# A change to a kernel

A Trainium2 kernel in raw Bass. Each change is traced through the code before it is run; then its result is given, and at the end why.

## The inputs

From the reference program:

~~~python
D_MODEL = 1024
BATCH = 1
SEQ = 256
DEPTH = 2
N_MIXERS = 2
SB_HEADS = 16
SB_HEAD_DIM = D_MODEL // SB_HEADS
Q_BLOCK = 128
RET_HEADS = 8
RET_QK_DIM = D_MODEL // RET_HEADS
RET_V_DIM = 2 * RET_QK_DIM
RET_CHUNK = 128
ROPE_BASE = 10000.0
N_EXPERTS = 16
N_GROUPS = 4
EXPERTS_PER_GROUP = N_EXPERTS // N_GROUPS
TOP_K = 2
D_EXPERT = D_MODEL // 2
N_SB = (DEPTH + 1) // 2
N_RET = DEPTH // 2
DEEPNORM_ALPHA = (2 * DEPTH) ** 0.25
DEEPNORM_BETA = (8 * DEPTH) ** -0.25
LN_EPS = 1e-5
DEPTH_2 = 1
SSM_WIDTH = D_MODEL // 2
SSM_GROUP = 16
SSM_GROUPS = SSM_WIDTH // SSM_GROUP
SSM_STATE = 64
DT_MIN = 1e-3
DT_MAX = 1e-1
ATTN_HEADS = 8
ATTN_KV_HEADS = 2
HEAD_DIM = 64
ATTN_WIDTH = ATTN_HEADS * HEAD_DIM
IDX_HEADS = 8
IDX_DIM = 32
TOPK_MAX = 256
ROPE_THETA = 10000.0
NEG_BIG = -1e30
PEER_HEADS = 8
PEER_KEYS = 128
PEER_EXPERTS = PEER_KEYS * PEER_KEYS
PEER_KEY_DIM = 128
PEER_TOPK = 16
PEER_CHUNK = 128
NORM_EPS = 1e-6
IN_WIDTH = sum(IN_SPLITS)
_drawn_inputs = setup_inputs
def setup_inputs(seed=0):
    out = dict(first_inputs(seed))
    for name, value in second_inputs(seed + 1).items():
        if name != "x":
            out[name + "_2"] = value
    return out
def setup_inputs(seed=0):
    import zlib
    import numpy as np
    out = dict(_drawn_inputs(seed))
    spreads = {}
    factors = {'ret_gn_g': 2.8,
     'a_re_2': 200.0,
     'norm_f_g_2': 22.945,
     'a_im_2': 30.376,
     'log_dt_2': 30.824,
     'b_re_2': 37.92,
     'b_im_2': 37.152,
     'c_re_2': 35.232,
     'c_im_2': 38.168}
    for name, (base, spread) in spreads.items():
        noise = np.random.default_rng([zlib.crc32(name.encode()), seed]).standard_normal(out[name].shape)
        drawn = base * np.exp(spread * noise) if base else spread * noise
        out[name] = __import__('jax').numpy.asarray(drawn.astype(out[name].dtype))
    for name, factor in factors.items():
        out[name] = (out[name] * factor).astype(out[name].dtype)
    return out
~~~

## The kernel

This version passes the check below. Parts that the changes do not touch are left out, as marked.

~~~python
from contextlib import ExitStack
import concourse.bass as bass
import numpy as np
from concourse import mybir
from concourse.alu_op_type import AluOpType as ALU
F32 = mybir.dt.float32
BF16 = mybir.dt.bfloat16
I32 = mybir.dt.int32
F32R = mybir.dt.float32r
U32 = mybir.dt.uint32
ACT = mybir.ActivationFunctionType
AX = mybir.AxisListType
P = 128
# ... lines 14 to 19 left out
RING = 4
# ... lines 21 to 40 left out
START = {}
# ... lines 42 to 45 left out
CHUNKS = _n
ROW = []
# ... lines 48 to 60 left out
SHORT = {START["in2"] + 3: KD * 136, START["w_glu"]: 4 * 512, START["peer_keys"]: 2048}
# ... lines 62 to 65 left out
class Core:
    def __init__(self, nc, ctx, inputs):
        self.nc = nc
        self.ctx = ctx
        self.A = inputs
        self.fetched = 0
        self.bank = ctx.enter_context(nc.psum_tensor("bank", [P, 8, 512], F32))
# ... lines 73 to 82 left out
        self.chunk_used = nc.alloc_semaphore("chunk_used")
# ... lines 84 to 87 left out
    def sb(self, name, shape, dt=F32):
        return self.ctx.enter_context(self.nc.sbuf_tensor(name, shape, dt))
# ... lines 90 to 108 left out
def fetch_chunks(sp, K, upto):
    upto = min(upto, CHUNKS)
    for n in range(K.fetched, upto):
        if n >= RING:
            sp.wait_ge(K.chunk_used, n - RING + 1)
        size = SHORT.get(n, CHUNK)
        sp.dma_start(K.ring[:, n % RING, 0:size], K.A["stream"][ROW[n], :, 0:size]).then_inc(K.landed[n % RING], 16)
    K.fetched = max(K.fetched, upto)
def wait_chunk(pe, K, n):
    pe.wait_ge(K.landed[n % RING], 16 * (n // RING + 1))
def token_product(pe, K, n, xT, banks, cols=COLS, kt=KD, start=True, stop=True):
    wait_chunk(pe, K, n)
    w = K.ring[:, n % RING, 0:kt * cols].rearrange("p (k c) -> p k c", k=kt)
    for tt in range(TT):
# ... lines 123 to 126 left out
class SplitProducts:
    Q = 4
    def __init__(self, K, scope, name, n0, x=None, x_done=False, w=None):
        split = lambda n, shape: scope.enter_context(K.nc.sbuf_tensor(f"{name}_{n}", [P] + shape, F32R))
        self.K, self.n0 = K, n0
# ... lines 132 to 134 left out
        self.hi_made, self.lo_made, self.used, self.x_high, self.x_low = (
            K.sem(f"{name}_{s}") for s in ("w_high", "w_low", "w_used", "x_high", "x_low"))
# ... lines 137 to 148 left out
    def high_quarter(self, act, n, q, by_columns):
        if q == 0:
            act.wait_ge(self.K.landed[n % RING], 16 * (n // RING + 1))
        done = self.Q * (n - self.n0) + q
        if done >= self.Q:
            act.wait_ge(self.used, done - self.Q + 1)
        act.activation(self.shaped(self.w_hi, q, by_columns), self.quarter(n, q, by_columns),
                       ACT.Copy).then_inc(self.hi_made, 1)
# ... lines 157 to 164 left out
    def feature_product(self, pe, n, bank0):
# ... lines 166 to 177 left out
        pe.sem_inc(self.K.chunk_used, 1)
    def token_quarter(self, pe, n, q, banks, x=None, part=0, start=True, stop=True):
        x_hi, x_lo = x or (self.x_hi, self.x_lo)
        pe.wait_ge(self.lo_made, self.Q * (n - self.n0) + q + 1)
        high, low = (self.shaped(w, q, False) for w in (self.w_hi, self.w_lo))
        for tt in range(TT):
# ... lines 184 to 188 left out
        last.then_inc(self.used, 1)
    def feature_step(self, pe, n, k, banks):
        if k == 0:
            pe.wait_ge(self.lo_made, self.Q * (n - self.n0 + 1))
        for q in range(self.Q):
# ... lines 194 to 198 left out
            if k == KD - 1:
                last.then_inc(self.used, 1)
    def retire(self, pe, n):
        pe.wait_ge(self.used, self.Q * (n - self.n0 + 1))
        pe.sem_inc(self.K.chunk_used, 1)
# ... lines 204 to 209 left out
    K.hT = sb("hT", [P, KD, T])
    K.mod = sb("mod", [P, 3 * D])
    K.ring = sb("ring", [P, RING, CHUNK])
    K.c_row = sb("c_row", [P, D])
    K.mods, K.mod_bias = sb("mods", [P, 4, MODS]), sb("mod_bias", [P, 4, MODS])
    K.ln_cols, K.cols = sb("ln_cols", [P, 2, 4, KD]), sb("cols", [P, 2, KD])
    K.router, K.router_b = sb("router", [P, KD, EXPERTS]), sb("router_b", [P, EXPERTS])
def split_buffers(K, scope):
    K.halves = scope.enter_context(K.nc.sbuf_tensor("halves", [P, 2, KD * T], F32R))
    K.x_hi, K.x_lo = (K.halves[:, i, :].rearrange("p (k t) -> p k t", k=KD) for i in range(2))
def weight_buffers(K, scope):
    with ExitStack() as chunks:
        K.early = chunks.enter_context(K.nc.sbuf_tensor("early", [P, 2, CHUNK], F32))
    K.w_hi, K.w_lo = (scope.enter_context(K.nc.sbuf_tensor(n, [P, 4, CHUNK // 4], F32R)) for n in ("w_hi", "w_lo"))
class Modulations:
    def __init__(self, K, scope, name, blocks, slots):
        self.K, self.blocks, self.slots = K, blocks, slots
        self.ring = scope.enter_context(K.nc.sbuf_tensor(f"{name}_mod_ring", [P, slots, D], F32))
        self.junk = K.mod[:, D:2 * D].bitcast(BF16).rearrange("p (b k) -> p b k", b=2)
        self.landed = [K.sem(f"{name}_mod_in{i}") for i in range(slots)]
        self.used = K.sem(f"{name}_mod_used")
    def fetch(self, sp, first, last):
        for b in range(first, last):
            if b >= self.slots:
                sp.wait_ge(self.used, b - self.slots + 1)
            row, p = self.blocks[b]
            sp.dma_start(self.ring[:, b % self.slots, :], self.K.A["ada_t"][row, p]).then_inc(self.landed[b % self.slots], 16)
    def fold(self, dve, first, last):
        c_wide = self.K.bank[:, 6:8, :].rearrange("p b c -> p (b c)")
        for b in range(first, last):
            row, p = self.blocks[b]
            dve.wait_ge(self.landed[b % self.slots], 16 * (b // self.slots + 1))
            if b >= 2:
                dve.wait_ge(self.used, b - 1)
            dve.tensor_tensor_reduce(out=self.junk[:, b % 2, :], in0=self.ring[:, b % self.slots, :], in1=c_wide, scale=1.0, scalar=0.0,
                                     op0=ALU.mult, op1=ALU.add, accum_out=self.K.mods[:, row, p:p + 1]).then_inc(self.used, 1)
# ... lines 246 to 251 left out
class GateRow:
    def __init__(self, K, name, row, banks):
        self.K, self.row, self.banks = K, row, banks
# ... lines 255 to 260 left out
    def scalar_diagonal(self, act, ks=range(KD)):
        act.wait_ge(self.column, 1)
        for k in ks:
            gate = self.K.mods[:, self.row, SPLIT_K + k:SPLIT_K + k + 1]
            act.activation(self.diag[:, k, :], self.K.ident, ACT.Copy, scale=gate).then_inc(self.diagonal, 1)
# ... lines 266 to 279 left out
    for tt in range(TT):
# ... lines 281 to 285 left out
def evacuate_turned(act, K, turned, evac):
    act.wait_ge(turned, 1)
    for b in range(4):
        act.activation(K.hT[:, 2 * b:2 * b + 2, :], K.bank[:, (6 + b) % 8, :].rearrange("p (k t) -> p k t", k=2),
                       ACT.Copy).then_inc(evac, 1)
# ... lines 291 to 296 left out
class LayerNorm:
    def __init__(self, K, scope, name, s, split=False, last=False, by_half=False, gated=False):
        self.K, self.s, self.split, self.last, self.by_half, self.gated = K, s, split, last, by_half, gated
# ... lines 300 to 306 left out
    def tensor_turn(self, pe, tt, occupied=0):
        occupy(pe, self.K, 6, occupied)
        for half in range(2):
# ... lines 310 to 318 left out
        K, mine = self.K, slice(tt * P, (tt + 1) * P)
# ... lines 320 to 332 left out
    def scalar_high(self, act, tt, half, ready, count):
        ks, mine = slice(4 * half, 4 * half + 4), slice(tt * P, (tt + 1) * P)
        act.wait_ge(ready, count)
        act.activation(self.K.x_hi[:, ks, mine], self.K.hT[:, ks, mine], ACT.Copy).then_inc(self.x_high, 1)
# ... lines 337 to 348 left out
        for half in range(2):
# ... lines 350 to 357 left out
        K, c, s, cols = self.K, self.c, self.s, slice(half * 512, (half + 1) * 512)
# ... lines 359 to 372 left out
        K, c, s = self.K, self.c, self.s
        dve.wait_ge(self.std_ready, tt + 1)
        c.do(dve.reciprocal(self.std[:, tt:tt + 1], self.std[:, tt:tt + 1]))
        for half in range(2):
# ... lines 377 to 380 left out
        K, c, mine = self.K, self.c, slice(tt * P, (tt + 1) * P)
# ... lines 382 to 391 left out
def affine_rows(sp, K, norm, g_row, b_row, rows_in):
    sp.dma_start(g_row, K.A["ln_g"][norm:norm + 1, :].to_broadcast([P, D])).then_inc(rows_in, 16)
    sp.dma_start(b_row, K.A["ln_b"][norm:norm + 1, :].to_broadcast([P, D])).then_inc(rows_in, 16)
def stick_breaking_stage(K):
# ... lines 396 to 399 left out
    with ExitStack() as stage:
# ... lines 401 to 412 left out
        with ExitStack() as scope, nc.Block() as block:
            products = SplitProducts(K, scope, "sb_in", n0, (K.x_hi, K.x_lo), True)
# ... lines 415 to 418 left out
            def _(sp):
                sp.dma_start(K.c_row[:], K.A["c_row"].to_broadcast([P, D])).then_inc(c_in, 16)
                sp.dma_start(K.mod_bias[:], K.A["ada_b"]).then_inc(small_in, 16)
# ... lines 422 to 429 left out
            def _(pool):
# ... lines 431 to 433 left out
                for k in range(KD):
                    pool.wait_ge(x_high, k + 1)
                    pool.tensor_tensor(K.x_lo[:, k, :], K.hT[:, k, :], K.x_hi[:, k, :].bitcast(F32), ALU.subtract).then_inc(x_low, 1)
# ... lines 437 to 461 left out
            def empty(eng, i, done):
# ... lines 463 to 467 left out
                for j in range(6):
# ... lines 469 to 477 left out
                    eng.wait_ge(K.chunk_used, n0 + j + 1)
# ... lines 479 to 494 left out
            def _(act):
                act.dma_start(K.consts[:], K.A["consts"]).then_inc(K.loaded, 16)
                act.dma_start(K.x[:], K.A["x_tokens"]).then_inc(K.loaded, 16)
                act.dma_start(K.ln_cols[:], K.A["ln_cols"]).then_inc(K.small_loaded, 16)
                act.dma_start(K.router[:], K.A["router_w"]).then_inc(K.small_loaded, 16)
                act.dma_start(K.router_b[:], K.A["router_b"].to_broadcast([P, EXPERTS])).then_inc(K.small_loaded, 16)
# ... lines 501 to 503 left out
                for b in range(4):
                    act.wait_ge(turned, 4 * (b + 1))
                    act.activation(K.hT[:, 2 * b:2 * b + 2, :], K.bank[:, b, :].rearrange("p (k t) -> p k t", k=2),
                                   ACT.Copy).then_inc(h_raw, 1)
                products.high(act, n0, True)
                act.wait_ge(bias_ready, 1)
                for k in range(KD):
                    act.wait_ge(mods.used, 2 * k + 2)
# ... lines 512 to 519 left out
                    act.activation(K.x_hi[:, k, :], K.hT[:, k, :], ACT.Copy).then_inc(x_high, 1)
# ... lines 521 to 532 left out
        z_made, z_abs, soft, sp_made, sp_masked, s_made, a_made, a_masked, o_made, o_done = (
            K.sem(f"sb_{s}") for s in ("z_made", "z_abs", "soft", "sp_made", "sp_masked", "s_made", "a_made",
                                       "a_masked", "o_made", "o_done"))
        act_chain = K.sem("sb_act")
        with nc.Block() as block:
# ... lines 538 to 546 left out
            def _(pe):
                for i in range(SB_HEADS + 4):
# ... lines 549 to 556 left out
                    if 0 <= h < SB_HEADS:
# ... lines 558 to 561 left out
                        pe.matmul(z[:, T:W], K.tri_neg, sp[:, T:W], start=False, stop=True,
                                  skip_group_check=True).then_inc(s_made, 1)
# ... lines 564 to 576 left out
            def _(dve):
                mods.fold(dve, FIRST + 5 * STEP, HEAD_MODS)
                for i in range(SB_HEADS + 5):
                    h = i - 1
                    if 0 <= h < SB_HEADS:
                        dve.wait_ge(soft, 2 * h + 2)
                        if h >= NB:
                            dve.wait_ge(s_made, h - NB + 1)
# ... lines 585 to 592 left out
            def _(act):
                for i in range(SB_HEADS + 2):
# ... lines 595 to 604 left out
                    if h >= 0:
                        act.wait_ge(s_made, h + 1)
# ... lines 607 to 623 left out
        with ExitStack() as scope, nc.Block() as block:
# ... lines 625 to 633 left out
            def _(pe):
                def product(tt, dh):
# ... lines 636 to 641 left out
                    if tt == TT - 1:
                        pe.wait_ge(norm.y_made, 2 * tt + dh + 1)
                        pe.sem_inc(K.chunk_used, 1)
# ... lines 645 to 663 left out
            def _(dve):
                c = Chain(dve, chain)
                dve.wait_ge(mods.used, REST)
# ... lines 667 to 684 left out
def moe_stage(K, layer):
# ... lines 686 to 688 left out
    s_ = lambda s: K.sem(f"{name}_{s}")
    exp_ready, exp_made, chosen_ready, ranks_made, weights_ready, flag_ready = (
        s_(s) for s in ("exp_ready", "exp_made", "chosen", "ranks", "weights", "flag"))
    silu_done, prod_done, hidden_done, chain, spread, copied = (
        s_(s) for s in ("silu", "prod", "hidden", "dve", "spread", "copied"))
    with ExitStack() as stage:
# ... lines 695 to 716 left out
        Q = 4
# ... lines 718 to 838 left out
        def tensor_gathered(pe):
# ... lines 840 to 869 left out
            def up_product(p):
                for m in range(2):
                    first_products(chunk(pe, 2 + m, p), p, 1, m).then_inc(K.chunk_used, 1)
# ... lines 873 to 951 left out
        def next_high(act, q):
            if q == 0:
                act.wait_ge(early_used, 2 * PAIRS)
                act.wait_ge(K.landed[n_end % RING], 16 * (n_end // RING + 1))
            act.activation(next_shaped(w_hi, q), next_quarter(q), ACT.Copy).then_inc(next_hi, 1)
        def scalar_gathered(act):
            def take_slots(part):
                for k in range(0, KD, 2):
                    act.wait_ge(gathered, KD * part + k + 1)
                    act.activation(slots[:, k, part * PART:(part + 1) * PART], K.bank[:, gathered_bank(part, k), 0:PART],
                                   ACT.Copy).then_inc(took_a, 1)
# ... lines 963 to 967 left out
            def take_hidden(p):
                act.wait_ge(turned, p + 1)
                act.activation(hidT[:].rearrange("p k s -> p (k s)"), K.bank[:, 5, :], ACT.Copy).then_inc(hid_taken, 1)
            def take_values(p):
                for dh in range(2):
                    act.wait_ge(y_gated, 2 * p + dh + 1)
                    act.activation(y_hi[:, dh * 512:(dh + 1) * 512], K.bank[:, 6 + dh, :], ACT.Copy).then_inc(y_high, 1)
# ... lines 975 to 983 left out
            for b in range(4):
                act.activation(hotT[:, 2 * b:2 * b + 2, :].rearrange("p a t -> p (a t)"), K.bank[:, b, :], ACT.Copy).then_inc(copied, 1)
# ... lines 986 to 998 left out
        def vector_gathered(dve, c_):
# ... lines 1000 to 1003 left out
            def make_hidden(p):
                dve.wait_ge(K.chunk_used, n0 + 4 * p + 4)
# ... lines 1006 to 1046 left out
        def tensor_dense(pe):
# ... lines 1048 to 1059 left out
            def upward(p):
                for m in range(2):
                    features(chunk(pe, 2 + m, p), m).then_inc(K.chunk_used, 1)
# ... lines 1063 to 1106 left out
        def scalar_dense(act):
# ... lines 1108 to 1115 left out
            for n in range(EXPERTS // 2):
                act.wait_ge(spread, n + 1)
                act.activation(w_all[:, 2 * n:2 * n + 2, :], K.bank[:, n % 4, :].rearrange("p (e t) -> p e t", e=2),
                               ACT.Copy, scale=-1.0).then_inc(copied, 1)
# ... lines 1120 to 1125 left out
        def vector_dense(dve, c):
            def make_hidden(p, first=False):
                dve.wait_ge(K.chunk_used, 4 * p + (n0 + 4))
# ... lines 1129 to 1157 left out
        with nc.Block() as block:
            @block.sync
            def _(sp):
                for m in range(2):
                    sp.dma_start(early[m], K.A["stream"][row0 + 4 + m]).then_inc(early_landed[m], 16)
                affine_rows(sp, K, 2 * layer, g_row, b_row, rows_in)
                assert K.fetched == n0 + RING
                with sp.Fori(0, PAIRS - 1) as i:
                    for slot in range(RING):
                        sp.wait_ge(K.chunk_used, RING * i + (n0 + slot + 1))
                        sp.dma_start(K.ring[:, slot, :], K.A["stream"][6 * i + (row0 + 6 + slot)]).then_inc(K.landed[slot], 16)
                    for m in range(2):
                        sp.wait_ge(early_used, 2 * i + (m + 1))
                        sp.dma_start(early[m], K.A["stream"][6 * i + (row0 + 10 + m)]).then_inc(early_landed[m], 16)
                K.fetched = n_end
                if norm.last:
                    sp.wait_ge(x_made, 8)
                    affine_rows(sp, K, 2 * layer + 1, g_row, b_row, rows_in)
                    sp.dma_start(K.c_row[:], K.A["norm1_g"].to_broadcast([P, D])).then_inc(gain_in, 16)
# ... lines 1177 to 1215 left out
            def _(act):
# ... lines 1217 to 1219 left out
                for n in range(4):
                    act.wait_ge(h_turned, n + 1)
                    act.activation(h_hi[:, n // 2, n % 2 * 512:(n % 2 + 1) * 512], K.bank[:, 4 + n, :], ACT.Copy).then_inc(h_high, 1)
# ... lines 1223 to 1232 left out
                if norm.last:
# ... lines 1234 to 1240 left out
                    for n in range(2 * TT):
                        tt, half = n // 2, n % 2
                        act.wait_ge(hn_turned, n + 1)
                        act.activation(K.hT[:, 4 * half:4 * half + 4, tt * P:(tt + 1) * P],
                                       K.bank[:, 4 + n, :].rearrange("p (k t) -> p k t", k=4), ACT.Copy).then_inc(hn_taken, 1)
# ... lines 1246 to 1297 left out
def retention_stage(K):
# ... lines 1299 to 1301 left out
    s_ = lambda s: K.sem(f"ret_{s}")
    small_in, pos_in, turns_ready, trig_ready, chain = (s_(s) for s in ("small_in", "pos_in", "turns", "trig", "dve"))
    act_done, dve_done, swapped, rotated, wide = (s_(s) for s in ("act_done", "dve_done", "swapped", "rotated", "c_wide"))
    s_made, decayed, o_made, o_copied, gn_in, centred = (
        s_(s) for s in ("s_made", "decayed", "o_made", "o_copied", "gn_in", "centred"))
    var_ready, std_ready, out_ready, turned, x_high, x_low, rows_in = (
        s_(s) for s in ("var", "std", "out", "turned", "x_high", "x_low", "rows_in"))
    with ExitStack() as stage:
# ... lines 1310 to 1319 left out
        products = SplitProducts(K, stage, "ret_all", n0, (K.x_hi, K.x_lo), True, (K.w_hi, K.w_lo))
# ... lines 1321 to 1341 left out
        with nc.Block() as block:
            @block.sync
            def _(sp):
                sp.dma_start(pos, K.A["positions"].to_broadcast([P, T])).then_inc(pos_in, 16)
                sp.dma_start(freq[:], K.A["inv_freq"]).then_inc(pos_in, 16)
                sp.dma_start(decay[:], K.A["decay"]).then_inc(small_in, 16)
                sp.dma_start(rows, K.A["ret_gn_g"].to_broadcast([P, 2 * D])).then_inc(gn_in, 16)
# ... lines 1349 to 1356 left out
            def _(pool):
                pool.sem_inc(products.lo_made, products.Q)
# ... lines 1359 to 1361 left out
            def _(pe):
# ... lines 1363 to 1368 left out
                def scores(h):
# ... lines 1370 to 1372 left out
                    qT, kT = qkT[:, h, :], qkT[:, KD + h, :]
                    pe.matmul(K.bank[:, 4, 0:T], kT[:, 0:P], qT, start=True, stop=True)
                    pe.matmul(K.bank[:, 4, T:W], kT[:, P:T], qT[:, P:T], start=True, stop=True).then_inc(s_made, 1)
# ... lines 1376 to 1445 left out
            def _(act):
                def copy_values(h):
                    act.wait_ge(o_made, h + 1)
                    act.activation(o[:, :, h, :], K.bank[:, 5, :].rearrange("p (t e) -> p t e", t=TT),
                                   ACT.Copy).then_inc(o_copied, 1)
# ... lines 1451 to 1454 left out
                def high_pair(p):
                    for h in (2 * p, 2 * p + 1):
                        act.wait_ge(turned, h + 1)
                        act.activation(x_hi[:, 2 * h:2 * h + 2, :], K.bank[:, 4 + h % 2, :].rearrange("p (k t) -> p k t", k=2),
                                       ACT.Copy).then_inc(x_high, 1)
                act.sem_inc(products.hi_made, products.Q)
                for j in range(CH):
                    if j == FROM:
                        act.wait_ge(rotated, 8)
                        act.activation(K.bank[:, 6:8, :].rearrange("p b c -> p (b c)"), K.c_row[:], ACT.Copy).then_inc(wide, 1)
# ... lines 1465 to 1480 left out
                    if j < 12:
                        act.wait_ge(K.chunk_used, n0 + j + 1)
                    if j < 4:
                        act.activation(qkT[:, 4 * j:4 * j + 2, :], source(j, 0).rearrange("p (c t) -> p c t", c=2),
                                       ACT.Copy, scale=1.0 if j < 2 else P ** -0.5).then_inc(act_done, 1)
                    elif j < 8:
                        act.activation(v[:, 2 * (j - 4):2 * (j - 3), 0, :], source(j, 0).rearrange("p (h e) -> p h e", h=2),
                                       ACT.Copy).then_inc(act_done, 1)
# ... lines 1489 to 1499 left out
            def _(dve):
# ... lines 1501 to 1514 left out
                def fade(h):
                    dve.wait_ge(s_made, h + 1)
# ... lines 1517 to 1560 left out
                for j in range(CH):
# ... lines 1562 to 1591 left out
                    if j < 8:
                        dve.wait_ge(K.chunk_used, n0 + j + 1)
# ... lines 1594 to 1605 left out
                dve.wait_ge(mods.used, len(LATER_MODS))
# ... lines 1607 to 1617 left out
def rms_norm_turn_stage(K, name, gain, before=None, load=None, room=None, out=None):
# ... lines 1619 to 1621 left out
    with ExitStack() as stage, nc.Block() as block:
# ... lines 1623 to 1627 left out
        def _(sp):
            sp.dma_start(g_row, K.A[gain].to_broadcast([P, D])).then_inc(row_in, 16)
# ... lines 1630 to 1668 left out
class Second:
    def __init__(self, K, scope, scan):
        self.K = K
# ... lines 1672 to 1674 left out
        self.qT = sb("qT", [P, 4, T])
# ... lines 1676 to 1695 left out
    def load(self, sp):
        A = self.K.A
        for i, n in enumerate(("a_re", "a_im", "log_dt")):
            sp.dma_start(self.par[:, i, :], A[n]).then_inc(self.par_in, 16)
        for j in range(0, S5_TILES, 4):
            sp.dma_start(self.bz[:, :, j:j + 4, :], A["b_channel"][:, :, j:j + 4, :]).then_inc(self.b_in[j // 4], 16)
            if j == 0:
                for i, n in enumerate(("c_re", "c_im")):
                    sp.dma_start(self.c_in[:, i, :, :], A[n]).then_inc(self.c_loaded, 16)
        sp.dma_start(self.rope[:, 0, :, :], A["rope64"]).then_inc(self.rope_in, 16)
        sp.dma_start(self.rope[:, 1, :, :], A["rope32"]).then_inc(self.rope_in, 16)
        sp.dma_start(self.d_skip[:], A["d_skip"]).then_inc(self.rope_in, 16)
# ... lines 1708 to 1713 left out
def second_mixer_stage(K, S, queries):
# ... lines 1715 to 1718 left out
    s_ = lambda s: K.sem(f"mix_{s}")
    unit_made, unit_taken, short_made, swapped, rotated, zeroed, chain = (
        s_(s) for s in ("unit_made", "unit_taken", "short_made", "swapped", "rotated", "zeroed", "dve"))
    angle_ready, angle_done, coef_ready, steps_ready, pool_chain, c_ready = (
        s_(s) for s in ("angle_ready", "angle_done", "coef", "steps", "pool", "c_ready"))
    abs_made = s_("abs")
    turns_made, frac_made, tab_done, bu_made, bu_used, s_ready, y_made, y_taken = (
        s_(s) for s in ("turns", "frac", "tab", "bu_made", "bu_used", "states", "y_made", "y_taken"))
    group_made, group_taken, gelu_done, sig_done, y_ready, gates_open, ssm_made, ssm_taken = (
        s_(s) for s in ("group_made", "group_taken", "gelu", "sig", "y_ready", "gates_open", "ssm_made", "ssm_taken"))
    idx_made, relu_done, score_ready, score_masked, pick_ready, pick_masked = (
        s_(s) for s in ("idx_made", "relu", "score", "score_masked", "pick", "pick_masked"))
    l_made, l_used, max_ready, exp_done, p_ready, p_turned, pT_ready, o_made, o_copied = (
        s_(s) for s in ("l_made", "l_used", "max", "exp", "p", "p_turned", "pT", "o_made", "o_copied"))
    attn_made, m_ready, m_turned, m_taken = (s_(s) for s in ("attn_made", "m", "m_turned", "m_taken"))
    out_made, x_added, squared, half_ready, std_made, norm_in, hn_ready, hn_turned, hn_high = (
        s_(s) for s in ("out_made", "x_added", "squared", "half_ready", "std", "norm_in", "hn", "hn_turned", "hn_high"))
# ... lines 1736 to 1756 left out
    with nc.Block() as block:
        @block.sync
        def _(sp):
# ... lines 1760 to 1762 left out
            sp.dma_start(norm_row[:], K.A["norm2_g"].to_broadcast([P, D])).then_inc(norm_in, 16)
# ... lines 1764 to 1799 left out
        def _(pe):
            def unit(i):
# ... lines 1802 to 1810 left out
                last.then_inc(K.chunk_used if q == 3 else unit_made, 1)
            def short(tt):
# ... lines 1813 to 1817 left out
                for k in range(KD):
                    last = pe.matmul(K.bank[:, tt, 0:cols], K.hT[:, k, own(tt)], w[:, k, :], start=(k == 0), stop=(k == KD - 1))
                last.then_inc(K.chunk_used if tt == 1 else short_made, 1)
            def gate_half(g, n, half):
# ... lines 1822 to 1829 left out
                w = K.ring[:, n % RING, :].rearrange("p (k c) -> p k c", k=KD)
                for k in range(4 * half, 4 * half + 4):
                    last = pe.matmul(K.bank[:, 6 + tt, :], K.hT[:, k, own(tt)], w[:, k, :], start=(k == 0), stop=(k == KD - 1))
                if half == 1:
                    last.then_inc(K.chunk_used if tt == 1 else group_made, 1)
# ... lines 1835 to 1900 left out
            def logits(n):
# ... lines 1902 to 1906 left out
                for h in range(2):
                    last = pe.matmul(K.bank[:, 2 + n % 2, h * T:h * T + (tt + 1) * P], S.qT[:, j, own(tt)],
# ... lines 1909 to 1932 left out
            def glu(i):
# ... lines 1934 to 1937 left out
                w = K.ring[:, n_glu % RING, 0:4 * 512].rearrange("p (k c) -> p k c", k=4)
# ... lines 1939 to 1942 left out
                last.then_inc(K.chunk_used if i == 1 else group_made, 1)
            def upward(n, xT, tt, dh, bank):
                w = K.ring[:, n % RING, :].rearrange("p (k c) -> p k c", k=4)
# ... lines 1946 to 1949 left out
            def ssm_up(g):
# ... lines 1951 to 1957 left out
                upward(n_ssm, S.yT, g // 2, g % 2, 6 + g % 2).then_inc(K.chunk_used if g == 3 else ssm_made, 1)
# ... lines 1959 to 1976 left out
            def attn_up(tt, dh):
# ... lines 1978 to 1983 left out
                upward(n_attn, S.yaT, tt, dh, 4 + 2 * tt + dh).then_inc(K.chunk_used if tt and dh else attn_made, 1)
# ... lines 1985 to 1991 left out
            def project_out(tt, dh):
# ... lines 1993 to 1996 left out
                w = K.ring[:, (n_out + dh) % RING, :].rearrange("p (k c) -> p k c", k=KD)
                for k in range(KD):
                    last = pe.matmul(K.bank[:, 2 * tt + dh, :], K.hT[:, k, own(tt)], w[:, k, :], start=(k == 0), stop=(k == KD - 1))
                last.then_inc(K.chunk_used if tt == 1 else out_made, 1)
# ... lines 2001 to 2022 left out
        def _(act):
            def turns(first, last):
                for j in range(first, last):
                    act.activation(tab(j, j + 1, 1), S.steps[:].unsqueeze(1), ACT.Copy, scale=C(7)[:, j:j + 1]).then_inc(turns_made, 1)
# ... lines 2027 to 2034 left out
            def take_unit(i):
                n, q = i // 4, i % 4
                if q == 3:
                    act.wait_ge(K.chunk_used, n_in + n + 1)
                else:
                    act.wait_ge(unit_made, 3 * n + q + 1)
                to = (S.uT[:, q, :] if n == 0 else S.qT[:, q, :] if n == 1 else
                      (kT[:, 0, :], S.qiT[:, 0, :], S.qiT[:, 1, :], kT[:, 1, :])[q])
                act.activation(to, K.bank[:, UNIT_BANKS[q], 0:T], ACT.Copy).then_inc(unit_taken, 1)
            def take_short(tt):
# ... lines 2045 to 2047 left out
                else:
                    act.wait_ge(K.chunk_used, n_in + 4)
                v = K.bank[:, tt, :]
                act.activation(S.vz[:, 0, tt, 0:64], v[:, 0:64], ACT.Copy)
                act.activation(S.vz[:, 1, tt, 64:P], v[:, 64:P], ACT.Copy)
                act.activation(S.wi[:, tt, :], v[:, P:136], ACT.Copy, scale=IDX_SCALE).then_inc(unit_taken, 1)
            def take_gate(g, n, place, function):
                if g % 2:
                    act.wait_ge(K.chunk_used, n + 1)
# ... lines 2057 to 2097 left out
            for j in range(7, NT):
                for h in gate_halves(j):
                    if h % 2:
                        take_gate(h // 2, n_gates + h // 4, h // 4, ACT.Copy)
# ... lines 2102 to 2108 left out
            act.wait_ge(K.chunk_used, n_glu + 1)
# ... lines 2110 to 2124 left out
            def take_turned(n):
# ... lines 2126 to 2129 left out
                act.activation(pT[:, n % 2, 0:2 * (tt + 1), :],
                               K.bank[:, 4 + n % 2, 0:2 * (tt + 1) * P].rearrange("p (m t) -> p m t", t=P),
                               ACT.Copy).then_inc(pT_ready, 1)
            exponentials(0)
            for n in range(len(units)):
# ... lines 2135 to 2137 left out
                if n < TT:
                    take_gate(8 + n, n_last, 3, ACT.Copy)
            act.wait_ge(group_taken, 10)
            act.activation(gates[:, 1, :, COLS:D], gates[:, 1, :, COLS:D], ACT.Sigmoid).then_inc(gates_open, 1)
            for tt in range(TT):
                for half in range(2):
                    act.wait_ge(m_turned, 2 * tt + half + 1)
                    act.activation(K.hT[:, 4 * half:4 * half + 4, own(tt)],
                                   K.bank[:, 4 + 2 * tt + half, :].rearrange("p (k t) -> p k t", k=4), ACT.Copy).then_inc(m_taken, 1)
# ... lines 2147 to 2157 left out
            def high_normed(n):
                act.wait_ge(hn_turned, n + 1)
                tt, half = n // 2, n % 2
                act.activation(queries.x_hi[:, 4 * half:4 * half + 4, own(tt)],
                               K.bank[:, 4 + n, :].rearrange("p (k t) -> p k t", k=4), ACT.Copy).then_inc(hn_high, 1)
# ... lines 2163 to 2172 left out
        def _(dve):
# ... lines 2174 to 2314 left out
            def scores(n):
# ... lines 2316 to 2340 left out
            def open_ssm(g):
                tt, cols = g // 2, slice(g % 2 * 512, (g % 2 + 1) * 512)
                if g == 3:
                    dve.wait_ge(K.chunk_used, n_ssm + 1)
# ... lines 2345 to 2349 left out
            for i in range(len(units) + 2):
                if i < len(units):
                    scores(i)
# ... lines 2353 to 2366 left out
            for n in range(4):
                tt, cols = n // 2, slice(n % 2 * 512, (n % 2 + 1) * 512)
                if n == 3:
                    dve.wait_ge(K.chunk_used, n_attn + 1)
# ... lines 2371 to 2374 left out
            def add_out(n):
                tt, cols = n // 2, slice(n % 2 * 512, (n % 2 + 1) * 512)
                if tt == 1:
                    dve.wait_ge(K.chunk_used, n_out + n % 2 + 1)
# ... lines 2379 to 2417 left out
PK_HEADS = 8
PK = 128
TOP = 16
SLOTS = 6
FETCHED = 4
ROWS_HELD = 8
QUAD = 4
# ... lines 2425 to 2433 stand in the diff
PAIR_AT = {FIRST_TOKEN + 1 + 3 * p: p for p in range(BESIDE_PICKS // 2)}
BESIDE_UNITS = 3 * GROUPS_LEFT
VALUES_FROM = BESIDE_PICKS + BESIDE_UNITS
TOKENS = P
class ExpertKeys:
    def __init__(self, K, stage):
        nc, self.K_A = K.nc, K.A
        sb = lambda n, s, dt=F32: stage.enter_context(nc.sbuf_tensor(f"peer_{n}", s, dt))
        self.H = sb("H", [P, PK, P])
# ... lines 2443 to 2474 left out
    def fetch(self, sp, n):
        source = self.K_A["peer_u"][n] if n < PK else self.K_A["peer_v"][n - PK]
# ... lines 2477 to 2489 left out
def peer_stage(K, S, products, first, scores, room, out):
    nc = K.nc
    s_ = lambda s: K.sem(f"peer_{s}")
# ... lines 2493 to 2497 left out
    tile_in, rows_in = first.tile_in, [s_(f"rows_in{i}") for i in range(ROWS_HELD)]
    (tile_used, gelu_done, chain, exp_ready, exp_done, gates_made, turned, index_made, selT_made, zeroed, spread, dotted, quad_gelu,
     acted, rows_used, a_ready, b_ready, g_made, h_gated, squared, x_added, h_ready, gain_in) = (
        s_(s) for s in ("tile_used", "gelu", "dve", "exp_ready", "exp_done", "gates_made", "turned", "index", "selT", "zeroed", "spread",
                        "dotted", "quad_gelu", "acted", "rows_used", "a_ready", "b_ready", "g_made", "h_gated", "squared",
                        "x_added", "h_ready", "gain_in"))
    a_hot, b_hot = (scores[:, i, 0:2 * QT * P].rearrange("p (b q i) -> p b q i", b=2, q=QT) for i in range(2))
    h_out = [scores[:, tt, 1024:2048] for tt in range(TT)]
    wide_row = lambda b: K.bank[:, 4 + 2 * b:6 + 2 * b, :].rearrange("p b c -> p (b c)")
    strip = lambda i: (0, 2, 1, 3)[i % QUAD]
    token = lambda i: P // QUAD * strip(i) + i // QUAD
    n_wq, n_keys = START["peer_wq"], START["peer_keys"]
    Q = products.Q
    q_taken, s_made, s_taken, x_high, x_made, tile_gated, ones_made = (
        s_(s) for s in ("q_taken", "s_made", "s_taken", "x_high", "x_made", "tile_gated", "ones"))
    x_row = K.mod[:, D:2 * D]
    qT = S.first_tables[:].rearrange("p (h t) -> p h t", t=T)
    def pairs_before(m):
        return VALUES_FROM // 2 + min(m * ((TOKENS - VALUES_FROM) // 2) // (PK - 6), (TOKENS - VALUES_FROM) // 2)
    with nc.Block() as block:
        @block.sync
        def _(sp):
            fetch_chunks(sp, K, CHUNKS)
            for n in range(FETCHED):
                first.fetch(sp, n)
            sp.wait_ge(products.used, 4 * Q)
            sp.wait_ge(x_made, 1)
            for n in range(FETCHED, 2 * PK):
                if n == SLOTS:
                    sp.dma_start(g_row, K.A["norm_f_g"].to_broadcast([P, D])).then_inc(gain_in, 16)
                if n >= SLOTS:
                    sp.wait_ge(tile_used, n - SLOTS + 1)
                first.fetch(sp, n)
# ... lines 2531 to 2533 left out
                    sp.wait_ge(h_ready, 2 * tt + (half + 1))
                    sp.dma_start(out[0].rearrange("(t p) d -> p t d", p=P)[:, tt, cols], h_out[tt][:, cols]).then_inc(K.stored, 16)
            sp.wait_ge(K.stored, 16 * 2 * TT)
        @block.tensor
        def _(pe):
            def query_quarter(j, q):
                done = Q * j + q + 1
# ... lines 2541 to 2546 stand in the diff
                    last = pe.matmul(query, low[:, k, :], products.x_hi[:, k, :], start=False, stop=(k == KD - 1))
                last.then_inc(products.used, 1)
# ... lines 2549 to 2572 stand in the diff
                if n % 4 == 0 and n >= 8:
                    if n - 8 < EARLY:
                        pe.wait_ge(gelu_done, n // 4 - 1)
                    else:
                        pe.wait_ge(tile_gated, (n - 8 - EARLY) // 4 + 1)
                u = first.slot(n).rearrange("p (k e) -> p k e", k=KD)
                for k in range(KD):
                    last = pe.matmul(K.bank[:, 2 + n // 4 % 2, n % 4 * P:(n % 4 + 1) * P], u[:, k, :], xT[:, k, :], start=(k == 0),
# ... lines 2581 to 2620 left out
            def values(m):
                n = PK + m
                pe.wait_ge(tile_in[n % SLOTS], 16 * (n // SLOTS + 1))
                for dh in range(2):
                    last = pe.matmul(K.bank[:, 2 + dh, :], H[:, m, :], first.slot(n)[:, dh * 512:(dh + 1) * 512], start=(m == 0),
                                     stop=(m == PK - 1))
                last.then_inc(tile_used, 1)
            for n in range(FIRST_TILES):
                keys(n)
            turn_picks(1, 6)
            for n in range(FIRST_TILES, EARLY):
                keys(n)
# ... lines 2633 to 2639 left out
            for e in range(GROUPS_LEFT // 2):
                n, m, p = EARLY + 8 * e, 4 * e, BESIDE_PICKS // 2 + 3 * e
                spread_pair(p)
                keys(n)
                weigh_pair(p)
                keys(n + 1)
                gate_unit(m)
                gate_unit(m + 1)
                keys(n + 2)
                pe.wait_ge(h_gated, m + 2)
                spread_pair(p + 1)
                keys(n + 3)
                weigh_pair(p + 1)
                keys(n + 4)
                gate_unit(m + 2)
                gate_unit(m + 3)
                keys(n + 5)
                pe.wait_ge(h_gated, m + 4)
                spread_pair(p + 2)
                keys(n + 6)
                weigh_pair(p + 2)
                keys(n + 7)
            pe.wait_ge(h_gated, UNITS)
            pe.wait_ge(tile_gated, GROUPS_LEFT)
            for m in range(PK):
                for p in range(pairs_before(m), pairs_before(m + 1)):
                    spread_pair(p)
                values(m)
                for p in range(pairs_before(m), pairs_before(m + 1)):
                    weigh_pair(p)
            values_of(QUADS - 1)
        @block.gpsimd
        def _(pool):
# ... lines 2673 to 2679 stand in the diff
                if i >= ROWS_HELD:
                    freed = (i - ROWS_HELD) // QUAD
                    pool.wait_ge(rows_used, freed + 1)
                pool.indirect_dma_start(rows[i % ROWS_HELD], None, K.A["peer_uv"],
                                        bass.IndirectOffsetOnAxis(ap=index[:, token(i):token(i) + 1], axis=0)
# ... lines 2685 to 2711 stand in the diff
                made = K.bank[:, 2 + g % 2, :].rearrange("p (n t) -> p n t", n=4)
                act.activation(H[:, 4 * g:4 * (g + 1), :] if 4 * g < EARLY else made, made, ACT.Gelu_apprx_tanh).then_inc(gelu_done, 1)
            def exponential(tt):
                act.wait_ge(exp_ready, 2 - tt)
                act.activation(sel[:, 2, tt, :], sel[:, 2, tt, :], ACT.Exp).then_inc(exp_done, 1)
            def open_quad(q):
                act.wait_ge(dotted, QUAD * (q + 1))
# ... lines 2719 to 2724 left out
                for g in range(QUAD):
                    t = token(QUAD * q + g)
                    act.activation(W[:, q % 2, g, 31:32], opened[:, q % 2, g:g + 1], ACT.Copy, scale=gates[:, t:t + 1]).then_inc(acted, 1)
# ... lines 2728 to 2730 left out
            for g in range(FIRST_TILES // 4):
# ... lines 2732 to 2734 left out
            for n in range(FIRST_TILES, EARLY):
# ... lines 2736 to 2757 left out
        def _(dve):
# ... lines 2759 to 2761 left out
            def pick_head(tt, h, dots_at):
                for half in range(2):
                    m = 2 * h + half
                    top_sixteen(dve, c, val[:, half, :], idx[:, half, :], scores[:, tt, m * PK:(m + 1) * PK])
# ... lines 2766 to 2774 left out
            def recover(tt):
# ... lines 2776 to 2780 left out
                hot = scores[:, tt, :].rearrange("p (a k j) -> p a k j", a=PK_HEADS, j=TOP)
# ... lines 2782 to 2823 left out
            def gate_tiles(g):
                dve.wait_ge(gelu_done, EARLY // 4 + g + 1)
                dve.wait_ge(h_gated, min(2 * g + 2, UNITS))
                h = H[:, EARLY + 4 * g:EARLY + 4 * (g + 1), :]
                made = K.bank[:, 2 + (EARLY // 4 + g) % 2, :].rearrange("p (n t) -> p n t", n=4)
                dve.tensor_tensor(h, h, made, ALU.mult).then_inc(tile_gated, 1)
            dve.tensor_tensor(xT[:], products.x_hi[:, :, 0:P].bitcast(F32), products.x_lo[:, :, 0:P].bitcast(F32), ALU.add).then_inc(x_made, 1)
# ... lines 2831 to 2838 stand in the diff
            dve.wait_ge(turned, 1)
            c.step(dve.tensor_copy(gates[:], K.bank[:, 6, 2 * P:3 * P]))
# ... lines 2841 to 2847 stand in the diff
            normalize(0)
            dve.wait_ge(turned, 2)
            dve.tensor_copy(selT[:], K.bank[:, 6, 0:3 * P].rearrange("p (r t) -> p r t", r=3)).then_inc(selT_made, 1)
            dve.wait_ge(selT_made, 1)
            gated_hot(0)
            gated_hot(1)
            dve.wait_ge(ones_made, 1)
# ... lines 2855 to 2871 left out
            for tt in range(TT):
                x = K.x[:, tt, :]
                dve.wait_ge(*((tile_used, 2 * PK), (rows_used, QUADS))[tt])
# ... lines 2875 to 2884 left out
def program(nc, inputs, out):
    with ExitStack() as ctx:
        K = Core(nc, ctx, inputs)
        with ExitStack() as scope:
# ... lines 2889 to 2901 left out
            with ExitStack() as second:
# ... lines 2903 to 2908 left out
                scores = scores_scope.enter_context(nc.sbuf_tensor("peer_scores", [P, TT, 2048], F32, side="right"))
        with ExitStack() as peer:
            keys = ExpertKeys(K, peer)
            peer_stage(K, S, queries, keys, scores, room, out)
# ... lines 2913 to 2958 left out
    before = np.exp((n + 1.0 + P - 1.0 - m) * lg)
    return np.concatenate([own, before], 2).astype(np.float32)
def layout(a):
# ... lines 2962 to 2967 left out
    stream = []
    for i in range(DEPTH):
        stream += [_chunks(a["sb_w_in"][0]), _chunks(a["sb_w_out"][0])] if i == 0 else [
            _chunks(a["ret_w_in"][0])] + [_chunks(a["ret_w_out"][0][r:r + D, c:c + COLS])
                                          for c in (0, COLS) for r in (0, D)]
        stream += _experts(a["moe_w_gate"][i], a["moe_w_up"][i], a["moe_w_down"][i])
    stream += [_chunks(u), _chunks(q[:, pair]), _chunks(np.concatenate([k, qi, ki, ki, ki, ki], 1)),
# ... lines 2975 to 2977 left out
    keys = np.stack([a["peer_k1_2"][0], a["peer_k2_2"][0]], 1)
    stream += [_short(keys.reshape(-1, P).T)]
    stream = np.concatenate(stream)
    assert stream.shape == (ROWS, P, CHUNK)
# ... lines 2982 to 2988 left out
    out = {
        "stream": stream,
# ... lines 2991 to 3034 left out
~~~

## The check

Each version is built for the chip and then run in the instruction-level simulator with its race detector on. The run must end, and the outputs must be finite and agree with the reference within bounds. A version can fail by a data race, a semaphore race, a deadlock, NaN or inf, wrong values, a read of memory that it has not written, or a refusal by the build. The simulator fills memory that was never written with NaN and refuses most reads of bytes that still belong to an earlier tile.

## Change 1, to the kernel above

~~~diff
--- before.py
+++ after.py
@@ -2425,9 +2425,10 @@
 QUADS = P // QUAD
 QT = 4
 UNITS = P // QT
-FIRST_TILES = 20
+FIRST_TILES = 16
+SCORE_BANKS = (4, 6, 2, 0)
 EARLY = 64
-FIRST_TOKEN = 26
+FIRST_TOKEN = 23
 PICKED_AT = 63
 GROUPS_LEFT = (PK - EARLY) // 4
 BESIDE_PICKS = 20
@@ -2541,6 +2542,8 @@
                 pe.wait_ge(products.lo_made, done)
                 high, low = (products.shaped(w, q, True) for w in (products.w_hi, products.w_lo))
                 query = K.bank[:, 2 * j + q // 2, (q % 2) * T:(q % 2 + 1) * T]
+                if j >= 2 and q == 0:
+                    pe.wait_ge(s_taken, 4 * (j - 1))
                 for k in range(KD):
                     pe.matmul(query, high[:, k, :], products.x_hi[:, k, :], start=(k == 0), stop=False)
                     pe.matmul(query, high[:, k, :], products.x_lo[:, k, :], start=False, stop=False)
@@ -2549,24 +2552,25 @@
                 if q == Q - 1:
                     pe.wait_ge(products.used, done)
                     pe.sem_inc(K.chunk_used, 1)
-            def key_scores(j):
-                if j == 0:
+            def key_scores(h):
+                if h == 0:
                     wait_chunk(pe, K, n_keys)
                 keys = K.ring[:, n_keys % RING, 0:2048].rearrange("p (m n) -> p m n", n=PK)
-                pe.wait_ge(q_taken, 2 * (j + 1))
+                pe.wait_ge(q_taken, h + 1)
                 for n, tt in enumerate((1, 0)):
-                    for i in range(4):
-                        m = 4 * j + i
-                        last = pe.matmul(K.bank[:, 2 * j + n, i * PK:(i + 1) * PK], qT[:, m, tt * P:(tt + 1) * P], keys[:, m, :],
-                                         start=True, stop=True)
+                    for m in (2 * h, 2 * h + 1):
+                        last = pe.matmul(K.bank[:, SCORE_BANKS[h // 2] + n, m % 4 * PK:(m % 4 + 1) * PK], qT[:, m, tt * P:(tt + 1) * P],
+                                         keys[:, m, :], start=True, stop=True)
                     last.then_inc(s_made, 1)
             for j in range(4):
                 for q in range(Q):
                     query_quarter(j, q)
-                    if j and q == 1:
-                        key_scores(j - 1)
-            key_scores(3)
-            pe.wait_ge(s_taken, 4)
+                    if q == 2:
+                        key_scores(2 * j)
+                    if j and q == 0:
+                        key_scores(2 * j - 1)
+            key_scores(7)
+            pe.wait_ge(s_taken, 12)
             pe.wait_ge(x_made, 1)
             def keys(n):
                 pe.wait_ge(tile_in[n % SLOTS], 16 * (n // SLOTS + 1))
@@ -2673,7 +2677,7 @@
             for j in range(1, 4):
                 products.low(pool, n_wq + j, True)
             pool.memset(W[:], 0.0).then_inc(zeroed, 1)
-            pool.wait_ge(s_made, 8)
+            pool.wait_ge(s_made, 16)
             pool.memset(H[:, EARLY:PK, :], 1.0).then_inc(ones_made, 1)
             pool.wait_ge(index_made, 1)
             for i in range(TOKENS):
@@ -2685,27 +2689,27 @@
                                         ).then_inc(rows_in[i % ROWS_HELD], 16)
         @block.scalar
         def _(act):
-            def take_queries(j):
-                act.wait_ge(K.chunk_used, n_wq + j + 1)
-                for half in range(2):
-                    act.activation(qT[:, 4 * j + 2 * half:4 * j + 2 * half + 2, :],
-                                   K.bank[:, 2 * j + half, :].rearrange("p (c t) -> p c t", c=2), ACT.Copy).then_inc(q_taken, 1)
-            def take_scores(j):
+            def take_query(h):
+                act.wait_ge(products.used, 2 * (h + 1))
+                act.activation(qT[:, 2 * h:2 * h + 2, :], K.bank[:, h, :].rearrange("p (c t) -> p c t", c=2), ACT.Copy).then_inc(q_taken, 1)
+            def take_scores(h):
                 for n, tt in enumerate((1, 0)):
-                    act.wait_ge(s_made, 2 * j + n + 1)
-                    act.activation(scores[:, tt, j * 512:(j + 1) * 512], K.bank[:, 2 * j + n, :], ACT.Copy).then_inc(s_taken, 1)
+                    act.wait_ge(s_made, 2 * h + n + 1)
+                    act.activation(scores[:, tt, 2 * h * PK:2 * (h + 1) * PK],
+                                   K.bank[:, SCORE_BANKS[h // 2] + n, h % 2 * 2 * PK:(h % 2 + 1) * 2 * PK], ACT.Copy).then_inc(s_taken, 1)
             act.activation(first.x_rows[0][:], x_row, ACT.Copy).then_inc(x_high, 1)
             act.activation(first.ident[:], K.ident, ACT.Copy)
-            for q in range(Q):
-                products.high_quarter(act, n_wq + 1, q, True)
             for j in range(4):
-                take_queries(j)
-                if j < 2:
-                    products.high_quarter(act, n_wq + j + 2, 0, True)
-                take_scores(j)
-                if j < 2:
-                    for q in range(1, Q):
-                        products.high_quarter(act, n_wq + j + 2, q, True)
+                for q in range(Q):
+                    if q % 2:
+                        take_query(2 * j + q // 2)
+                    if j < 3:
+                        products.high_quarter(act, n_wq + j + 1, q, True)
+                    if q == 2:
+                        take_scores(2 * j)
+                    if j and q == 0:
+                        take_scores(2 * j - 1)
+            take_scores(7)
             act.wait_ge(x_made, 2)
             def gelu(g):
                 act.wait_ge(tile_used, 4 * (g + 1))
@@ -2831,8 +2835,7 @@
             dve.wait_ge(x_high, 1)
             dve.tensor_tensor(first.x_rows[1][:], x_row, first.x_rows[0][:].bitcast(F32), ALU.subtract).then_inc(x_made, 1)
             for h in range(PK_HEADS):
-                if h % 2 == 0:
-                    dve.wait_ge(s_taken, h + 1)
+                dve.wait_ge(s_taken, 2 * h + 1)
                 pick_head(1, h, lambda place: None)
             recover(1)
             normalize(1)
@@ -2841,7 +2844,7 @@
             c.do(dve.tensor_copy(selT[:, 1, :], K.bank[:, 6, P:2 * P]))
             c.do(dve.scalar_tensor_tensor(index[:], K.bank[:, 6, 0:P], float(PK), selT[:, 1, :], ALU.mult, ALU.add))
             dve.sem_inc(index_made, 1)
-            dve.wait_ge(s_taken, 8)
+            dve.wait_ge(s_taken, 16)
             for h in range(PK_HEADS):
                 pick_head(0, h, dot_at)
             recover(0)
~~~

### Trace

1. The hunks in order.
 - Constants: `FIRST_TILES` 20→16, `FIRST_TOKEN` 26→23, new `SCORE_BANKS = (4, 6, 2, 0)`.
 - Tensor `query_quarter`: new wait `s_taken >= 4*(j-1)` at q == 0 for j >= 2.
 - Tensor `key_scores(h)`: per head, banks `SCORE_BANKS[h//2]+n`, `q_taken >= h+1`, two `s_made` per head; new interleave; final `s_taken >= 12`.
 - Pool: `s_made >= 16`.
 - Scalar: `take_query(h)` waits `products.used`, `take_scores(h)`, new loop that also makes the high quarters of chunk n_wq+1 inside j = 0.
 - Vector: `s_taken >= 2*h+1` for each head, later `s_taken >= 16`.

2. Query banks. Quarter (j,q) writes bank 2j+q//2, columns (q%2)*256, so head h = 2j+q//2 fills bank h after quarters 2h and 2h+1. `take_query(h)` waits `products.used >= 2(h+1)`. `last.then_inc(products.used, 1)` gives one per quarter, so 2(h+1) is exactly both quarters. The old code waited `chunk_used`; that count follows `used` anyway. Head 0 needs 2, head 7 needs 16 = 4Q. Agrees with `sp.wait_ge(products.used, 4 * Q)`.

3. Score banks. Heads 0,1 use 4,5; heads 2,3 use 6,7; heads 4,5 use 2,3; heads 6,7 use 0,1. Even h covers columns 0:256, odd h 256:512 (m%4 = 0,1 or 2,3). `take_scores` reads `h%2*256` onward, 256 wide, into scores columns 256h:256h+256. Shapes and columns agree with m = 2h, 2h+1.

4. Tensor order by hand.
 - j=0: q0, q1, q2, then key_scores(0), q3.
 - j=1: q0, key_scores(1), q1, q2, key_scores(2), q3.
 - j=2: q0 (waits s_taken>=4), key_scores(3), q1, q2, key_scores(4), q3.
 - j=3: q0 (waits s_taken>=8), key_scores(5), q1, q2, key_scores(6), q3; key_scores(7).
 Scores run in order 0..7, so `s_made` counts 2h+n+1 are right.

5. Is a bank written while another party holds it? Query j=2 writes banks 4,5, used by scores 0,1; s_taken>=4 means heads 0,1 both taken (two each). Query j=3 writes 6,7, used by scores 2,3; s_taken>=8 means heads 0..3. Scores 4,5 write banks 2,3, held by queries 2,3: key_scores(4) waits q_taken>=5, so heads 2,3 were read. Scores 6 write banks 0,1: q_taken>=7 covers heads 0,1. Scores 0 write 4,5 first: the earlier contents come from the previous stage, which ends with its block.

6. Same-bank collision of PE writes against ACT reads. take_query(h) reads bank h after both of its quarters. Next quarter goes to bank h+1. key_scores(1) writes banks 4,5 columns 256:512 while the Scalar engine could still be reading take_scores(0) from banks 4,5. Old code wrote a whole bank before any read. Does anything order key_scores(1) after take_scores(0)? key_scores(1) waits q_taken>=2, i.e. take_query(1). Is take_query(1) after take_scores(0) on Scalar? The Scalar loop gives the answer.

7. Scalar order. j=0: high(1,0); take_query(0), high(1,1); q=2: high(1,2), take_scores(0); q=3: take_query(1), high(1,3). j=1: high(2,0), take_scores(1); take_query(2), high(2,1); high(2,2), take_scores(2); take_query(3). So take_scores(0) precedes take_query(1), whose increment fires on completion; the Trainium skill's page "PSUM — Partial Sum Buffer" says ScalarE's queue is strict FIFO and that engine-attached updates fire on completion. Hence q_taken>=2 implies take_scores(0) finished. Bank 4/5 is clear.
 For h=3 (banks 6,7): q_taken>=4 is take_query(3), after take_scores(2). h=5 (banks 2,3): q_taken>=6 is take_query(5) at j=2 q=3, after take_scores(4) at q=2. h=7: take_query(7) after take_scores(6). Within one head, n=0's read of bank X runs against n=1's write of bank X+1: different banks.

8. Query group sharing a bank: quarters 2h, 2h+1 are successive groups in one bank, each closed, as before. Scores groups closed singly.
 `start` of the second head's scores clears bits only, data of head 0 stays; nothing accumulates later.

9. Deadlock hunt. high(j+1, q) waits `used >= done-4+1`, with done = Q*(n-n0)+q. If n0 = n_wq, high(1,0) waits used>=1: quarter 0, which needs lo_made>=1 from earlier-made halves (chunk n_wq's highs come from the previous stage, since neither version makes them here). high(1,1) used>=2, high(1,2) used>=3, high(1,3) used>=4.
 - take_scores(0) waits s_made 1: PE key_scores(0) after q2, needs q_taken>=1 from take_query(0), already issued. `wait_chunk(n_keys)` needs landing; that chunk is 4 past n_wq or so. If slot n_keys reuses that of n_wq, it needs chunk_used for n_wq, which PE raises only after j=0 q3.

10. That point deserves numbers. `fetch_chunks`: chunk n waits `chunk_used >= n-RING+1`. Stream order ends with `keys` as the last piece, after peer_wq. The query loop runs n_wq+j for j=0..3, so peer_wq has four chunks and n_keys = n_wq+4, unless other chunks stand between. Then n_keys waits chunk_used >= n_wq+1, i.e. chunk n_wq retired. In `query_quarter` that `pe.sem_inc(K.chunk_used, 1)` comes at `q == Q - 1`, j=0.

11. New PE order: j=0 reaches `key_scores(0)` after q == 2, and at h == 0 executes `wait_chunk(pe, K, n_keys)` before q == 3. The keys chunk cannot be fetched before chunk_used reaches n_wq+1. Can another increment supply it? chunk_used counts one per retired chunk and starts here at n_wq; PE is the only engine in the printed block that raises it, and it is parked. The landed count is `16*(n//RING+1)` of slot n_keys%4 = n_wq%4, which n_wq itself satisfied only to 16 less.
 The old order met key_scores(0) at j=1, q=1, after chunk n_wq was retired, so it closed.

12. Could the quarter loop retire chunk n_wq earlier, or could it be that START makes n_keys nearer? Both names come from START; the stream shows `_short(keys…)` last, with some pieces unseen before it (lines 2975 to 2977). wq is [1024, 8·2·128 = 2048] columns at 512 per chunk, which is four chunks; `products.used, 4 * Q` agrees. Chunk order is u, q, k…, then peer_wq. If peer_keys followed directly, n_keys = n_wq+4; any further piece makes it later, still worse. RING = 4 is printed. Only if the keys stood before wq would the wait pass, yet they are appended after every other piece, and `START["peer_keys"]` names that last row.

13. The other places. Final `s_taken >= 12` frees heads 0..5; first key tiles write banks 2,3, used by heads 4,5: covered. Turns of picks use bank 6, whose queries 6 were taken by q_taken. Later use of banks 0,1 stands in unprinted lines; head 7's scores must be read there first, and Scalar's order offers it. Vector waits 2h+1: tt=1 of head h is the first of its pair, so right. FIRST_TILES 16 divides by 4, and `gelu` loops 4 groups; the FIRST_TOKEN fit against unprinted lines is not decidable here.

14. Weighing. Bank sharing and counts close; the riskiest of them, key_scores(1) against take_scores(0), is closed by take_query(1). The wait of step 11 is certain on every schedule: Tensor waits for keys in the ring, Sync waits for chunk n_wq's retirement, which Tensor performs only after that wait. A hang is forecast.

Verdict before the run: it deadlocks (chance of passing: 6 in 100).

### Result

The version deadlocked.

~~~text
DeadlockException: Deadlock detected!
simulate(): machine quiescent with 32 timeline(s) still parked — deadlock:
  core 0 I-10103: parked on SemWait { wait: SyncWait { sync_type: semaphore, id: 104, ant_name: Some("chunk_used"), wait_mode: sem_ge_imm, wait_value: Some(102), wait_reg: None }, receive_overhead_ns: 0 }
  core 0 I-10700: parked on SemWait { wait: SyncWait { sync_type: semaphore, id: 101, ant_name: Some("landed1"), wait_mode: sem_ge_imm, wait_value: Some(432), wait_reg: None }, receive_overhead_ns: 12 }
  core 0 I-13798: parked on SemWait { wait: SyncWait { sync_type: semaphore, id: 115, ant_name: Some("peer_wq_w_high"), wait_mode: sem_ge_imm, wait_value: Some(8), wait_reg: None }, receive_overhead_ns: 35 }
  core 0 I-14337: parked on SemWait { wait: SyncWait { sync_type: semaphore, id: 216, ant_name: Some("peer_s_made"), wait_mode: sem_ge_imm, wait_value: Some(1), wait_reg: None }, receive_overhead_ns: 8 }
[cut]
~~~

## Trying a fix

Steps 10 and 11 found it: `chunk_used` 102 is Sync's fetch of chunk 105 into slot 1, and `landed1` 432 is Tensor's `wait_chunk` for it. `key_scores(0)` must follow quarter 3, which retires chunk 101. Scalar's `peer_s_made` 1 and Pool's `peer_wq_w_high` 8 follow from it.

~~~diff
--- before.py
+++ after.py
@@ -2566,5 +2566,5 @@
                 for q in range(Q):
                     query_quarter(j, q)
-                    if q == 2:
+                    if q == (2 if j else Q - 1):
                         key_scores(2 * j)
                     if j and q == 0:
~~~

Quarter 3 of chunk 101 needs only halves made before this loop, so Tensor retires the chunk while Scalar waits in `take_scores(0)`. The keys then land, and `key_scores(0)` needs only `take_query(0)`, already issued. Scalar still takes scores 0 before `take_query(1)`, so banks 4 and 5 stay guarded. Later waits close by count. The remaining risk is in left-out lines that use `FIRST_TOKEN`, `FIRST_TILES` or banks 0 and 1; it is moderate. Chance of passing: 85 in 100.

The patched version passed the check.

The run confirms that placing `key_scores(0)` after quarter 3 removes the cycle; it was not run on a chip. The patch cures the fault. It gives up head 0's scores ahead of quarter 3, and Scalar's last high quarter of chunk 102 waits behind `take_scores(0)`. That the halves of chunk 101 are made before the loop rests on left-out lines. The constants were not tested alone.

## Why change 1 failed

The deciding rule comes from the code: `fetch_chunks` refills a ring slot only after its old chunk is retired. Before the change the first `key_scores` call stood at j = 1, q = 1, after Tensor had retired chunk `n_wq`. A chip would hang too; the Trainium skill's page "Debugging Trainium Hangs" lists unsatisfiable semaphore waits as a cause.

The trace in hindsight. The forecast was right, and steps 10 and 11 decided it.

Steps 10 and 12 rested on left-out lines for the order of the stream. The printed wait values fix `n_keys` alone. That the gap is no more than four follows from the earlier kernel, which passed with its first `key_scores` call after only chunk `n_wq` of the query chunks was retired; the patched version passes with the same order.

Step 9's placing of chunk `n_wq`'s first highs in an earlier stage rested on left-out lines too; with four there, the parked wait for 8 fits seven made. The bank checks of steps 5 to 7 rest on waits and a Scalar order that the patched version keeps, and it passed the check. Step 13 left `FIRST_TOKEN` open; the patched version passes with 23.

To carry over. When a change moves a consumer of a ring-buffered chunk earlier in an engine's program, compute which older chunk must be retired before its slot is refilled, and check that no retirement which that refill needs stands behind the consumer's wait, in the same engine or in one that waits for it.
